# A change to a kernel

A Trainium2 kernel in raw Bass. Each change is traced through the code before it is run; then its result is given, and at the end why.

## The inputs

From the reference program:

~~~python
D_MODEL = 1024
BATCH = 1
SEQ = 1024
DEPTH = 1
DEC_BATCH = 8
DEC_SEQ = 4
PAST_LEN = 2048
PAGE_SIZE = 128
H_A = 8
DH_A = 64
W_A = H_A * DH_A
Q_BLOCK = 128
H_B = 8
DH_B = 64
W_B = H_B * DH_B
DECAY_LORA = 64
AAA_LORA = 64
GATE_LORA = 128
GN_EPS = 64e-5
N_GROUPS = 4
EXPERTS_PER_GROUP = 8
N_EXPERTS = N_GROUPS * EXPERTS_PER_GROUP
TOP_K_IN_GROUP = 2
D_EXPERT = 256
ROUTE_BLOCK = 256
NORM_EPS = 1e-6
FOX_COLS = 3 * W_A + H_A
RW_COLS = 3 * W_B + DECAY_LORA + AAA_LORA + GATE_LORA
GATE_COLS = 2 * D_MODEL
IN_COLS = FOX_COLS + RW_COLS + GATE_COLS
FOX_SPLITS = (W_A, 2 * W_A, 3 * W_A)
RW_SPLITS = (W_B, 2 * W_B, 3 * W_B, 3 * W_B + DECAY_LORA, 3 * W_B + DECAY_LORA + AAA_LORA)
kernel_name = "fox_rwkv7_hier_moe_step"
~~~

The reference program's inputs, by name, type and shape:

~~~text
x_prompt: float32 [1, 1024, 1024]
x_sample: float32 [8, 4, 1024]
cache_k: float32 [1, 160, 128, 8, 64]
cache_v: float32 [1, 160, 128, 8, 64]
cache_logf: float32 [1, 160, 128, 8]
page_table: int32 [8, 16]
state_wkv: float32 [1, 8, 8, 64, 64]
state_shift: float32 [1, 8, 1792]
norm_mix: float32 [1, 1024]
w_in: float32 [1, 1024, 5384]
b_f: float32 [1, 8]
mu_rw: float32 [1, 1792]
w0: float32 [1, 512]
w2: float32 [1, 64, 512]
a0: float32 [1, 512]
a2: float32 [1, 64, 512]
g2: float32 [1, 128, 512]
k_k: float32 [1, 512]
k_a: float32 [1, 512]
r_k: float32 [1, 8, 64]
lnx_w: float32 [1, 512]
lnx_b: float32 [1, 512]
p_a: float32 [1, 512, 1024]
p_b: float32 [1, 512, 1024]
w_o: float32 [1, 1024, 1024]
norm_ffn: float32 [1, 1024]
w_grp: float32 [1, 1024, 4]
w_exp: float32 [1, 1024, 32]
we_gate: float32 [1, 32, 1024, 256]
we_up: float32 [1, 32, 1024, 256]
we_down: float32 [1, 32, 256, 1024]
norm_final: float32 [1024]
~~~

## The kernel

This version passes the check below. Parts that the changes do not touch are left out, as marked.

~~~python
from contextlib import ExitStack, contextmanager
from itertools import accumulate
import numpy as np
import concourse.bass as bass
from concourse import mybir
P = 128
D = 1024
KD = D // P
SEQ, NB, TS = 1024, 8, 4
NS = NB * TS
NT = SEQ + NS
TT = SEQ // P
NTT = TT + 1
H, DH, W = 8, 64, 512
HP = H // 2
PAST, PAGE = 2048, 128
NPG = PAST // PAGE
NE, GR, EPG, DE = 32, 4, 8, 256
R = 96
EARLY = 2
FIN_ROWS = 224
RW = 3 * W + 64 + 64 + 128
FOX = 3 * W + H
C = 64
NCH = SEQ // C
GATE_N, GATE_RING = NT // 3, 3
SUB = 32
# ... lines 28 to 50 left out
X = mybir.AxisListType.X
# ... lines 52 to 54 left out
VEC_AT, _n = {}, 0
# ... lines 56 to 59 left out
def shape_constants():
# ... lines 61 to 71 left out
    row, key = np.arange(P), np.arange(NS)
# ... lines 73 to 90 left out
CONST_AT, _n = {}, 0
# ... lines 92 to 99 left out
        self.sem, self.n = sem, 0
    def done(self, ins):
        ins.then_inc(self.sem, 1)
        self.n = self.n + 1
# ... lines 104 to 108 left out
def build(nc, a, upto=99):
    with ExitStack() as ctx:
        e = Shared()
        e.nc, e.a, e.ctx = nc, a, ctx
        e.sems, spare = {}, []
        def sem(name):
            if name not in e.sems:
                e.sems[name] = spare.pop() if spare else nc.alloc_semaphore(name=name)
            return e.sems[name]
        e.sem = sem
        e.sb = lambda name, shape, dt=F32: ctx.enter_context(nc.sbuf_tensor(name, shape, dt))
# ... lines 120 to 127 left out
        e.ones = e.sb("ones", [P, SEQ])
# ... lines 129 to 139 left out
        e.gate_d = dram("gate_rows", (2 * KD + HP, P, NT))
# ... lines 141 to 151 left out
        for n, stage in enumerate(STAGES):
            if n <= upto:
                stage(e)
            if n + 1 < len(STAGES):
                done = list(e.sems.values())
                e.sems.clear()
                spare.extend(nc.alloc_semaphore(name=f"stage{n + 1}_{x}") for x in range(SEMAPHORES[n + 1]))
                nc.clear_and_free_semaphores(done)
@contextmanager
def memory(e):
    with ExitStack() as ctx:
        sb = lambda name, shape, dt=F32: ctx.enter_context(e.nc.sbuf_tensor(name, shape, dt))
        ps = lambda name, shape, dt=F32: ctx.enter_context(e.nc.psum_tensor(name, shape, dt))
# ... lines 165 to 182 left out
def stage_fox(e):
    nc, a, sem = e.nc, e.a, e.sem
    N3 = NT // 3
    st = e.steps["dve"]
# ... lines 187 to 215 left out
    with memory(e) as (sb, ps), nc.Block() as block:
# ... lines 217 to 219 left out
        table, index = sb("table", [P, NB * NPG], I32), sb("page_index", [P, NB * NPG], I32)
# ... lines 221 to 229 left out
        spare = v_tok[:].rearrange("p t n -> p (t n)")
# ... lines 231 to 254 left out
        early = [(e.oaT.rearrange("p h n -> p (h n)")[:, NT:NT + 6 * W].rearrange("p (i n) -> p i n", n=W), 6),
# ... lines 256 to 296 left out
        def _(sp):
# ... lines 298 to 327 left out
            for t in range(NTT):
# ... lines 329 to 334 left out
                if t == 5:
                    sp.wait_ge(c_stored, 16)
                    for s in range(2):
                        sp.dma_start(ckb[:, 0, s], e.c_rows[s:s + 1, :].to_broadcast([P, SEQ])).then_inc(ck_loaded[0], 16)
# ... lines 339 to 344 left out
            sp.dma_start(a["logf_out"][0:SEQ, :].rearrange("(t p) h -> p t h", p=P), logf_tok[:, 0:TT, :]).then_inc(stored, 16)
            sp.dma_start(a["logf_out"][SEQ:NT, :], logf_tok[0:NS, TT, :]).then_inc(stored, 16)
            sp.wait_ge(stored, 16 * (NTT + 2))
            for s in range(2):
                sp.dma_start(ckb[:, 1, s], e.c_rows[2 + s:3 + s, :].to_broadcast([P, SEQ])).then_inc(ck_loaded[1], 16)
# ... lines 350 to 358 left out
            for b, used in ((0, 30), (1, 30), (2, 31), (3, 31)):
                sp.wait_ge(pages_used, used)
                sp.dma_start(e.xnT[:, 2 * b:2 * b + 2], e.xn_d[:, 2 * b:2 * b + 2]).then_inc(e.xn_back[b], 16)
        @block.gpsimd
        def _(pool):
# ... lines 364 to 375 left out
            pool.dma_start(table[:], a["page_table"].to_broadcast([P, NB * NPG])).then_inc(table_loaded, 16)
# ... lines 377 to 384 left out
            pool.tensor_scalar(index[:], table[:], float(PAGE), e.c("token")[:, 0:1], ALU.mult, ALU.add).then_inc(index_set, 1)
# ... lines 386 to 406 left out
        def _(pe):
# ... lines 408 to 602 left out
            def values(g, n):
# ... lines 604 to 641 left out
        def _(act):
# ... lines 643 to 674 left out
            act.activation(ex, ex, ACT.Ln, bias=e.ones[0:H, 0:1]).then_inc(ln_ready, 1)
            for t in range(1, NTT):
                keep_values(t)
            def weigh(u, s):
                p, t = UNITS_A[u]
                n, at = (t + 1) * P, (2 * p + s) * TT + t
                act.wait_ge(biased, 2 * u + s + 1)
                act.activation(prob[:, u % 2, s, 0:n], prob[:, u % 2, s, 0:n], ACT.Exp, scale=-1.0,
                               bias=stat[:, u % 2, s, 0:1], accum_out=e.sums[:, at:at + 1]).then_inc(exped, 1)
# ... lines 684 to 693 left out
            for u in range(NU):
# ... lines 695 to 702 left out
                if u % TT == 1 and 1 <= u // TT < HP - 1:
                    p = u // TT + 1
                    act.wait_ge(biased, 2 * TT * (p - 1))
# ... lines 706 to 713 left out
        def _(dve):
            dve.memset(e.ones[:], 1.0).then_inc(ones_set, 1)
# ... lines 716 to 738 left out
            dve.tensor_copy(spread[0:NS, TT], rstd[0:NS, TT:NTT].to_broadcast([NS, P])).then_inc(spread_set, 1)
# ... lines 740 to 834 left out
            def keys(g, n):
# ... lines 836 to 848 left out
                if n == CHUNKS - 1:
# ... lines 850 to 856 left out
                    dve.tensor_reduce(stat_d[:, 9:10], stat_d[:, 0:9], X, ALU.min).then_inc(d_biased, 1)
            def values(g, n):
# ... lines 859 to 888 left out
def stage_rwkv_front(e):
    nc, a, sem = e.nc, e.a, e.sem
# ... lines 891 to 912 left out
    st = e.steps["dve"]
# ... lines 914 to 918 left out
    with memory(e) as (sb, ps), nc.Block() as block:
# ... lines 920 to 922 left out
        last = sb("shift_last", [P, 14, NB + 1])
        t0, t2, t3, t4 = (sb(f"rw_t{n}", [P, NT]) for n in (0, 2, 3, 4))
# ... lines 925 to 935 left out
        def _(sp):
# ... lines 937 to 949 left out
            for n in range(3, len(ORDER) + GATES // 2):
                sp.wait_ge(made, 2 * (n - 1))
                sp.dma_start(w[:, n % 2], a["w_in"][8 + ORDER[n] if n < len(ORDER) else 22 + n - len(ORDER)]).then_inc(w_loaded[n % 2], 16)
                if n < 3 + NTT:
                    sp.dma_start(e.y2_d.rearrange("(u p x) (h d) -> u p (x h) d", p=P, x=2, h=2)[n - 3],
                                 e.const[:, 0:512].unsqueeze(1).to_broadcast([P, 4, 512])).then_inc(y2_filled, 16)
# ... lines 956 to 963 left out
            def store_gate(h):
                j, at = h // 2, slice(h % 2 * HN, h % 2 * HN + HN)
                sp.wait_ge(gate_kept, h + 1)
                sp.dma_start(e.gate_d[j, :, at], (t3, t0)[j][:, at]).then_inc(gate_stored, 16)
# ... lines 968 to 976 left out
            sp.dma_start(a["shift_out"], last[:]).then_inc(stored, 16)
# ... lines 978 to 1055 left out
        def _(act):
            for u in range(NU):
# ... lines 1058 to 1064 left out
                if u in at_z:
# ... lines 1066 to 1069 left out
                    act.activation(quarters(t0[:]), banks, ACT.Sigmoid, bias=e.v("w0")[:, p:p + 1]).then_inc(sg, 1)
# ... lines 1071 to 1109 left out
        def _(dve):
            sums_turned.settle(dve)
            dve.reciprocal(over_sums[:], qp[0:H * TT, 0, 0:P]).then_inc(kept_sums, 1)
# ... lines 1113 to 1117 left out
            def shift(n, d):
# ... lines 1119 to 1122 left out
                dve.tensor_copy(last[:, j, 1:], u[:, SEQ + TS - 1:NT:TS]).then_inc(last_kept, 1)
# ... lines 1124 to 1132 left out
            spare = e.alpha[:, HP - 1], e.beta[:, HP - 1]
# ... lines 1134 to 1137 left out
            for p in range(HP):
# ... lines 1139 to 1157 left out
                dve.tensor_tensor(t1[:, m], t3[:, m], t0[:, m], ALU.subtract).then_inc(cum_ready, 1)
# ... lines 1159 to 1189 left out
def stage_rwkv_scan(e):
    nc, a, sem = e.nc, e.a, e.sem
# ... lines 1192 to 1203 left out
    with memory(e) as (sb, ps), nc.Block() as block:
# ... lines 1205 to 1208 left out
        state, grown = sb("state_t", [P, HP, C]), sb("state_grown", [P, HP, C])
# ... lines 1210 to 1213 left out
        blocks, spare = sb("t_blocks_sb", [P, SUB, SUB]), sb("t_spare", [P, SUB // 2, SUB])
# ... lines 1215 to 1234 left out
        def _(sp):
# ... lines 1236 to 1239 left out
            for n, (kind, x) in enumerate(UNITS):
                if n == len(UNITS) - 1:
                    sp.wait_ge(q["state_ready"], NCH + 1)
                    sp.dma_start(a["wkv_prompt"], state[:]).then_inc(stored, 16)
                sp.wait_ge(q["unit_kept"], n + 1)
                if n == last_gain:
                    sp.dma_start(e.mix_first, a["p_ab"][0, :, 0:HP]).then_inc(e.mix_first_loaded, 16)
                j, third = divmod(x, 3)
                row, r = (j if kind == "gate" else 2 * KD + j), n % GATE_RING
                sp.dma_start(e.gate_d[row, :, third * GATE_N:(third + 1) * GATE_N], gate[:, r]).then_inc(gate_stored[r], 16)
# ... lines 1250 to 1255 left out
        def _(pool):
# ... lines 1257 to 1264 left out
            def store_blocks(g):
# ... lines 1266 to 1269 left out
                for y in range(2):
                    pool.wait_ge(turned, 2 * g + y + 1)
                    for x, b, at in quarters:
                        pool.dma_start(to(1, x, b)[:, y * SUB // 2:(y + 1) * SUB // 2], spare[at]).then_inc(turned_stored, 16)
# ... lines 1274 to 1473 left out
        def _(dve):
            st = e.steps["dve"]
            dve.memset(state[:], 0.0).then_inc(q["state_ready"], 1)
            product = spare[:].rearrange("p i j -> p (i j)")
            def solve(g):
# ... lines 1479 to 1490 left out
                for y in range(2):
# ... lines 1492 to 1494 left out
                    dve.tensor_copy(spare[:], half).then_inc(turned, 1)
                    yield
            def mask_grams(c, b):
# ... lines 1498 to 1500 left out
                dve.tensor_tensor(rt[:, b].rearrange("p y k h n -> p (y k h) n"),
                                  grams_p[:].rearrange("p y k h x n -> p (y k h) x n")[:, :, 0],
                                  e.c("upper_diag").unsqueeze(1).to_broadcast([P, 8, C]), ALU.mult).then_inc(q["kept_g"], 1)
# ... lines 1504 to 1507 left out
            def new_state(c):
                dve.wait_ge(q["made_s"], c + 1)
                dve.tensor_tensor(by_class(grown[:]), by_class(state[:]), s_p, ALU.add).then_inc(q["state_add"], 1)
# ... lines 1511 to 1514 left out
            def centre(c):
                dve.wait_ge(q["made_o"], c + 1)
                dve.reduce_sum(stat[:, 0].rearrange("p (y h) -> p y h", y=2), o_p, X).then_inc(q["gn_sum"], 1)
# ... lines 1518 to 1523 left out
                dve.reduce_sum(stat[:, 1], sqr[:], X).then_inc(q["gn_var"], 1)
            def normalise(c):
# ... lines 1526 to 1528 left out
                dve.tensor_tensor(sqr[:], cent[:], stat[:, 3].unsqueeze(2).to_broadcast([P, HP, C]),
# ... lines 1530 to 1555 left out
def stage_mix(e):
    nc, a, sem = e.nc, e.a, e.sem
    st = e.steps["dve"]
    WA = 5
# ... lines 1560 to 1562 left out
    e.late = e.mix_mem.enter_context(nc.sbuf_tensor("late", [P, KD * (NT + D + GR + NE)], F32))
    e.mixedT = e.late[:, 0:KD * NT].rearrange("p (k n) -> p k n", k=KD)
    e.wo = e.late[:, KD * NT:KD * (NT + D)].rearrange("p (k n) -> p k n", k=KD)
    e.wr = e.late[:, KD * (NT + D):].rearrange("p (k n) -> p k n", k=KD)
    e.select = e.mix_mem.enter_context(nc.sbuf_tensor("select", [P, NS], F32))
    next_loaded, table_zero, gain_loaded, table_set = (sem("wo_loaded"), sem("table_zero"), sem("rs_gain_loaded"),
                                                       sem("table_set"))
    wa_loaded, wb_loaded = [sem(f"mix_wa_loaded{b}") for b in range(WA)], sem("mix_wb_loaded")
# ... lines 1571 to 1573 left out
    made, gated, summed, used = sem("mix_made"), sem("mix_gated"), sem("mix_summed"), sem("mix_used")
    ob_ready = sem("mix_ob_ready")
    state_loaded, state_done, stored = sem("rs_state_loaded"), sem("rs_state_done"), sem("rs_stored")
# ... lines 1577 to 1585 left out
    with memory(e) as (sb, ps), nc.Block() as block:
        wa, wb = sb("mix_wa", [P, WA, HP, P]), sb("mix_wb", [P, KD, HP, P])
        gate = sb("mix_gate", [P, 2, NT])
        gain = sb("rs_gain", [P, HP, NT])
        part = sb("mix_part", [P, 2, HN])
        parts = sb("mix_sample_parts", [P, 512])
        empty = sb("empty", [P, NE * e.CAP // P * 4], I32)
        spare = e.xnT.rearrange("p k n -> p (k n)")
        state = spare[:, 0:2048].rearrange("p (h b v) -> p h b v", h=HP, b=NB)
        uv_m = spare[:, 2048:4096].rearrange("p (h b v) -> p h b v", h=HP, b=NB)
        by_token = lambda x: spare[:, 4096 + 256 * x:4352 + 256 * x].rearrange("p (h v) -> p h v", h=HP)
        by_feature = lambda x: spare[:, 5120 + 128 * x:5248 + 128 * x].rearrange("p (h n) -> p h n", h=HP)
        xs, cur, uv, bg = (by_token(x) for x in range(4))
        rb, al, xt, oT, cent, sq, rstd = (by_feature(x) for x in range(7))
        gs = spare[:, 6192:6704].rearrange("p (r n) -> p r n", n=NS)
# ... lines 1601 to 1609 left out
        heads = [(p, s, slice(64 * s, 64 * s + 64)) for p in range(HP) for s in range(2)]
        low = lambda s: slice(64 * s, 64 * s + NS)
        high = lambda s: slice(64 * s + NS, 64 * s + 64)
# ... lines 1613 to 1635 stand in the diff
            sp.wait_ge(table_set, 16)
            sp.wait_ge(stored, 16)
        @block.gpsimd
# ... lines 1639 to 1641 left out
        def _(pe):
            def product(n, weights, src):
                if n >= NBK:
                    pe.wait_ge(used, n - NBK + 1)
# ... lines 1646 to 1660 left out
            def sum_parts(v):
                pe.wait_ge(select_set, 1)
                pe.wait_ge(parts_kept, v + 1)
                for j in range(HP):
                    mm = pe.matmul(sp_bank[:, v // 2, v % 2 * HP + j], parts[:, j * P:(j + 1) * P], e.select[:],
# ... lines 1666 to 1679 left out
            def from_states():
                pe.wait_ge(state_loaded, 16)
                for p in range(HP):
                    for b in range(NB):
                        at = slice(b * TS, b * TS + TS)
                        for s in range(2):
                            hs = slice(64 * s, 64 * s + 64)
                            pe.matmul(xo[hs, p, :, at], state[hs, p, b, :], e.sample[hs, p:p + 15:14, at],
# ... lines 1688 to 1724 left out
            for j in range(KD):
                if j:
                    pe.wait_ge(wa_loaded[j % WA], 16 * (j // WA + 1))
                else:
                    pe.wait_ge(e.mix_first_loaded, 16)
                if j == 3:
                    pe.wait_ge(wa_loaded[0], 16)
# ... lines 1732 to 1745 left out
            pe.wait_ge(wb_loaded, 16)
# ... lines 1747 to 1759 left out
        def _(act):
            def keep_parts(v):
# ... lines 1762 to 1764 left out
                act.copy(parts[:], parts_p[:]).then_inc(parts_kept, 1)
# ... lines 1766 to 1776 left out
        def _(dve):
# ... lines 1778 to 1805 left out
            def mask_uv():
                dve.wait_ge(u_ready, 8)
                dve.wait_ge(tok_kept, 3)
                for p in range(HP):
                    ins = dve.tensor_tensor(uv_m[:, p], uv[:, p].unsqueeze(1).to_broadcast([P, NB, DH]),
                                            e.c("seq").unsqueeze(2).to_broadcast([P, NB, DH]), ALU.mult)
# ... lines 1812 to 1816 left out
            def add_state(p):
                dve.wait_ge(s_made, p + 1)
                dve.tensor_tensor(state[:, p], state[:, p], (ba, bc)[p % 2][:].rearrange("p (b v) -> p b v", b=NB),
                                  ALU.add).then_inc(s_added, 1)
                dve.wait_ge(s_added, p + 1)
                dve.tensor_tensor(state[:, p], state[:, p], e.sample_decay[:, p].unsqueeze(2).to_broadcast([P, NB, DH]),
# ... lines 1823 to 1827 left out
            def finish():
                dve.wait_ge(root, 1)
                dve.wait_ge(gain_loaded, 16)
# ... lines 1831 to 1836 left out
                for p in range(HP):
                    ob = e.obT[:, p, SEQ:NT]
                    ins = dve.scalar_tensor_tensor(ob, ob, e.v("lnx_b")[:, p:p + 1], gain[:, p, SEQ:NT], ALU.add, ALU.mult)
                ins.then_inc(obs_ready, 1)
            def branch_a(n):
# ... lines 1842 to 1844 left out
                dve.tensor_tensor(e.mixedT[:, j, at:at + HN], gate[:, j % 2, at:at + HN], banks[n % NBK][:],
                                  ALU.mult).then_inc(used, 1)
            def branch_b(n):
# ... lines 1848 to 1853 left out
                dve.tensor_tensor(part[:, m % 2], gate[:, j % 2, at:at + HN], banks[n % NBK][:], ALU.mult).then_inc(used, 1)
                dve.wait_ge(used, n + 1)
# ... lines 1856 to 1860 left out
            for n in range(2 * KD):
                branch_a(n)
                if n in (4, 5, 6, 7):
                    p = n - 4
                    dve.wait_ge(gain_loaded, 16)
                    ob = e.obT[:, p, 0:SEQ]
                    dve.scalar_tensor_tensor(ob, ob, e.v("lnx_b")[:, p:p + 1], gain[:, p, 0:SEQ], ALU.add,
# ... lines 1868 to 1898 left out
            dve.wait_ge(summed, 2 * KD)
            st.then(dve, dve.tensor_tensor(ps_s, gs[:, KD:], sp_bank[:, 1], ALU.mult))
            st.then(dve, dve.tensor_tensor(mixed_s, mixed_s, ps_s, ALU.add))
# ... lines 1902 to 1911 stand in the diff
FINALS = tuple((HALF_ROWS * i, HALF_ROWS) for i in range(2 * (GR - 1))) + tuple(
    (at, P) for at in range(FIN_ROWS * (GR - 1), NT, P))
N_EARLY = 2 * (GR - 1)
BUFFER_OF = (0, 1, 2, 3, 4, 5, 0, 1, 6)
N_BUFFERS = 7
def stage_experts(e):
    nc, a, sem = e.nc, e.a, e.sem
    st = e.steps["dve"]
    NW, NG, TILES = 4, NE // 4, NE * R // P
    NL = NW - EARLY
    BATCHES = ((0, 4), (4, 7), (7, NTT))
# ... lines 1923 to 1926 left out
    x1_stored, h_turned, hT_ready, logits_made, logits_kept = (sem("x1_stored"), sem("h_turned"), sem("hT_ready"),
                                                              sem("logits_made"), sem("logits_kept"))
    r_exp_in, r_exped, r_exp2_in, r_exped2, m_ready, ranked = (sem("r_exp_in"), sem("r_exped"), sem("r_exp2_in"),
                                                              sem("r_exped2"), sem("r_m_ready"), sem("r_ranked"))
# ... lines 1931 to 1937 stand in the diff
    made_gu, silu, acted, a_turned, aT_ready = (sem(f"moe_{n}") for n in ("made_gu", "silu", "acted", "a_turned", "aT_ready"))
    made_y, y_ready = sem("moe_made_y"), sem("moe_y_ready")
    count_set, order_ready, ordered, final_loaded = (sem("count_set"), sem("order_ready"), sem("ordered"),
# ... lines 1941 to 1944 left out
    more = {n: sem(f"more_{n}") for n in ("ent gathered loaded turned hT_act hT_dve made_gu silu acted a_turned aT_ready "
                                          "made_y y_ready scattered go").split()}
    with memory(e) as (sb, ps), nc.Block() as block:
        wgu_early, wd_early = sb("wgu", [P, EARLY, KD, 2 * DE]), sb("wd", [P, EARLY, 2, D])
        wgu_late = e.late[:, 0:NL * KD * 2 * DE].rearrange("p (u k n) -> p u k n", u=NL, k=KD)
        wd_late = e.late[:, NL * KD * 2 * DE:NL * 6 * D].rearrange("p (u k n) -> p u k n", u=NL, k=2)
        wgu = [wgu_early[:, u] for u in range(EARLY)] + [wgu_late[:, u] for u in range(NL)]
        wd = [wd_early[:, u] for u in range(EARLY)] + [wd_late[:, u] for u in range(NL)]
        x = e.late[:, NL * 6 * D:(NL * 6 + NW) * D].rearrange("p (u n) -> p u n", u=NW)
        ent = sb("moe_ent", [P, TILES, 4], I32)
        wo, wr = e.wo, e.wr
        spare = e.obT[:].rearrange("p h n -> p (h n)")
        rhT = spare[:, 2 * D:4 * D].rearrange("p (b k n) -> p b k n", b=2, k=KD)
        y = spare[:, 0:NW * D].rearrange("p (u n) -> p u n", u=NW)
        junk = e.beside_x1[:, 0:D]
        first = e.beside_x1[:, D:2 * D].rearrange("p (c n) -> p c n", c=2)
        hT = e.beside_x1[:, 0:2 * D].rearrange("p (d k n) -> p d k n", d=2, k=KD)
        act_g, act = (e.beside_x1[:, 2 * D + b * 2 * DE:2 * D + (b + 1) * 2 * DE].rearrange("p (d n) -> p d n", d=2)
                      for b in range(2))
        over_x1 = e.x1.rearrange("p t d -> p (t d)")
        pairs_of = lambda v, n: [v[:, b * 2 * D:(b + 1) * 2 * D].rearrange("p (j d) -> p j d", j=2) for b in range(n)]
        fy = (pairs_of(over_x1, 4) + pairs_of(wgu_early[:, 0].rearrange("p k n -> p (k n)"), 2)
              + pairs_of(x.rearrange("p u n -> p (u n)"), 1))
        gain = over_x1[:, 8 * D:9 * D]
# ... lines 1969 to 1976 left out
        el, cand, o1, o2, both, tmp = (n9(n) for n in "el cand o1 o2 both tmp".split())
        prev = sb("r_prev", [P, NTT + 1, NE])
        s = sb("r_small", [P, 16, NTT])
# ... lines 1980 to 1989 stand in the diff
        hp = ps("h_p", [P, 2, 512])
        lp = ps("lg_p", [P, 512])
        rp = ps("rank_p", [P, 512])
        turned_p = hp[:].rearrange("p c (k n) -> p (c k) n", n=P)
        yp, gu, ap = xp[0], [xp[1][:, b] for b in range(2)], lp
        weight = lambda t: ent[:, t, 2:3].bitcast(F32)
        scale = lambda t: ent[:, t, 3:4].bitcast(F32)
# ... lines 1997 to 2000 left out
        def gather_rows(pool, out, token, done):
            pool.indirect_dma_start(out=out, out_offset=None, in_=e.x1_d, in_offset=bass.IndirectOffsetOnAxis(ap=token, axis=0),
                                    bounds_check=NTT * P - 1, oob_is_err=False).then_inc(done, 16)
        def scatter_rows(pool, src, row, done):
            pool.indirect_dma_start(out=e.y2_d, out_offset=bass.IndirectOffsetOnAxis(ap=row, axis=0), in_=src, in_offset=None,
# ... lines 2006 to 2040 left out
        def high_half(eng, d, n, done):
            gain_t = e.v("norm_ffn")[:, half:].unsqueeze(2).to_broadcast([P, half, n])
# ... lines 2043 to 2059 left out
        def _(sp):
# ... lines 2061 to 2063 left out
            sp.dma_start(first_rows[:], a["first_rows"]).then_inc(w_early, 16)
# ... lines 2065 to 2067 left out
            for t in range(NTT):
                sp.wait_ge(added, t + 1)
                sp.dma_start(e.x1_d[t * P:(t + 1) * P, :], e.x1[:, t]).then_inc(x1_stored, 16)
            for u in range(NL):
                sp.dma_start(wgu_late[:, u], a["we_gu"][EARLY + u]).then_inc(gu_loaded[EARLY + u], 16)
            for u in range(NL):
                sp.dma_start(wd_late[:, u], a["we_down"][EARLY + u]).then_inc(wd_loaded[EARLY + u], 16)
            table = e.table_d.rearrange("(g x c) k -> c x g k", x=4, c=e.CAP)
# ... lines 2076 to 2083 stand in the diff
                sp.dma_start(wgu[u], a["we_gu"][ex]).then_inc(gu_loaded[u], 16)
            def load_down(u, ex):
                sp.dma_start(wd[u], a["we_down"][ex]).then_inc(wd_loaded[u], 16)
            for g in range(1, NG):
# ... lines 2088 to 2093 left out
                if g == 1:
                    sp.wait_ge(ordered, 16 * NTT)
                    early = FIN_ROWS * (GR - 1)
                    sp.dma_start(fent[0:HALF_ROWS, 0:N_EARLY], e.order_d[0:early].rearrange("(i p) k -> p i k", p=HALF_ROWS)
                                 ).then_inc(final_loaded, 16)
                    sp.dma_start(fent[:, N_EARLY:], e.order_d[early:].rearrange("(i p) k -> p i k", p=P)).then_inc(final_loaded, 16)
                    sp.wait_ge(x1_stored, 16 * NTT)
                    sp.dma_start(gain, a["norm_final"].to_broadcast([P, D])).then_inc(final_loaded, 16)
# ... lines 2102 to 2107 left out
            def body(m, ex, r):
                sp.wait_ge(more["gathered"], 16 * m + 16)
# ... lines 2110 to 2112 left out
        @block.gpsimd
        def _(pool):
            for i, (t0, t1) in enumerate(BATCHES):
# ... lines 2116 to 2131 stand in the diff
            for t in range(NTT):
                pool.indirect_dma_start(out=e.order_d, out_offset=bass.IndirectOffsetOnAxis(ap=place_of[:, t:t + 1], axis=0),
# ... lines 2134 to 2145 left out
            for t in range(TILES):
# ... lines 2147 to 2161 left out
                scatter_rows(pool, y[:, t % NW], ent[:, t, 1:2], scattered[t % NW])
                if t + NW < TILES:
                    gather_rows(pool, x[:, t % NW], ent[:, t + NW, 0:1], gathered[t % NW])
# ... lines 2165 to 2173 left out
            def body(m, ex, r):
                pool.dma_start(more_ent[:], e.table_d[ds(ex * e.CAP + r * R, R), :]).then_inc(more["ent"], 16)
                pool.wait_ge(more["ent"], 16 * m + 16)
                pool.sem_inc(more["go"], 1)
                gather_rows(pool, x[0:R, 0], more_ent[:, 0:1], more["gathered"])
# ... lines 2179 to 2191 left out
        def _(pe):
            def out(t, part):
                if part == 0 and t >= 2:
                    pe.wait_ge(added, t - 1)
                for k in range(part * half, (part + 1) * half):
                    for c in range(2):
                        mm = pe.matmul(xp[t % 2][:, c], e.mixedT[:, k, (t - 1) * P:t * P], wo[:, k, c * 512:(c + 1) * 512],
# ... lines 2199 to 2201 left out
            def out_sample(part):
                for c in range(2):
                    if part == 0:
                        for k in range(KD):
                            at = slice(k % 4 * NS, k % 4 * NS + NS)
                            mm = pe.matmul(hp[at, c], e.mixedT[:, k, SEQ:NT], wo[:, k, c * 512:(c + 1) * 512],
                                           start=(k < 4), stop=(k >= 4))
                        mm.then_inc(first_made, 1)
                    else:
                        pe.wait_ge(first_kept[c], 1)
                        mm = pe.matmul(xp[0][0:NS, c], e.select[:], first[:, c], start=True, stop=True)
# ... lines 2213 to 2221 left out
            def logits(t):
# ... lines 2223 to 2225 left out
                for k in range(KD):
                    mm = pe.matmul(lp[:, 0:GR + NE], rhT[:, t % 2, k], wr[:, k], start=(k == 0), stop=(k == KD - 1))
                mm.then_inc(logits_made, 1)
            def rank(i):
                t0, t1 = BATCHES[i]
                at = slice(t0 * NE, t1 * NE)
                pe.wait_ge(m_ready, i + 1)
                pe.matmul(rp[:, at], e.c("before"), both[:, t0:t1].rearrange("p t e -> p (t e)"), start=True, stop=False)
                mm = pe.matmul(rp[:, at], e.ones[:, 0:P], prev[:, t0:t1].rearrange("p t e -> p (t e)"), start=False, stop=True)
                if t1 == NTT:
                    mm = pe.matmul(rp[:, 480:480 + NE], e.ones[:, 0:P], prev[:, NTT], start=True, stop=True)
# ... lines 2237 to 2251 stand in the diff
            out_sample(1)
            out(1, 1)
            turn_rows(0)
# ... lines 2255 to 2259 left out
            for t in range(2, NTT):
# ... lines 2261 to 2266 left out
                for i, (_, t1) in enumerate(BATCHES):
# ... lines 2268 to 2271 left out
            rank(len(BATCHES) - 1)
            first_entries(len(BATCHES) - 1)
            def turn(t):
                pe.wait_ge(gathered[t % NW], 16 * (t // NW + 1))
# ... lines 2276 to 2314 left out
            def body(m, ex, r):
                pe.wait_ge(more["gathered"], 16 * m + 16)
# ... lines 2317 to 2329 left out
        def _(act_e):
            def exps(i):
                t0, t1 = BATCHES[i]
                act_e.wait_ge(r_exp_in, i + 1)
                act_e.activation(gd[:, t0:t1], gd[:, t0:t1], ACT.Exp).then_inc(r_exped, 1)
                act_e.wait_ge(r_exp2_in, i + 1)
                act_e.activation(s[:, 8, t0:t1], s[:, 7, t0:t1], ACT.Exp).then_inc(r_exped2, 1)
# ... lines 2337 to 2348 left out
            act_e.activation(x.rearrange("p u (x n) -> p (u x) n", n=P), e.c("ident").unsqueeze(1).to_broadcast([P, NW * KD, P]),
                             ACT.Copy, scale=0.0).then_inc(x_zero, 1)
# ... lines 2351 to 2362 left out
            for t in range(TILES):
# ... lines 2364 to 2367 left out
                if t == 0:
                    act_e.wait_ge(first_ent, 2)
# ... lines 2370 to 2382 left out
        def _(dve):
# ... lines 2384 to 2390 left out
            st.done(dve.memset(nowhere[:, 0:2], NOWHERE / P))
            st.done(dve.memset(nowhere[:, 2:4], 0.0))
            do(dve.memset(prev[:, 0], 0.0))
            def add(t):
# ... lines 2395 to 2397 left out
                dve.tensor_tensor(e.x1[0:n, t], e.x1[0:n, t], xp[t % 2][0:n].rearrange("p c n -> p (c n)"),
                                  ALU.add).then_inc(added, 1)
            def norm(t):
                dve.wait_ge(h_turned, t + 1)
                dve.tensor_tensor(rhT[:, t % 2], turned_p, e.v("norm_ffn").unsqueeze(2).to_broadcast([P, KD, P]),
# ... lines 2403 to 2409 left out
            def choose_group(i):
                t0, t1 = BATCHES[i]
                n, b = t1 - t0, slice(t0, t1)
                G, E = lg[:, b, 0:GR], lg[:, b, GR:]
                w4 = lambda v: v.unsqueeze(2).to_broadcast([P, n, GR])
                by_group = lambda v: v.rearrange("p t (g k) -> p (t g) k", g=GR)
                wide = lambda v: v.rearrange("p t g -> p (t g)").unsqueeze(2).to_broadcast([P, n * GR, EPG])
                dve.wait_ge(logits_kept, t1)
                do(dve.reduce_max(s[:, 0, b], G, X))
                dve.tensor_tensor(gd[:, b], G, w4(s[:, 0, b]), ALU.subtract).then_inc(r_exp_in, 1)
                do(dve.tensor_tensor(eq[:, b], G, w4(s[:, 0, b]), ALU.is_equal))
                do(dve.scalar_tensor_tensor(eq[:, b], eq[:, b], -99.0, e.c("expert_id")[:, 0:GR].unsqueeze(1).to_broadcast([P, n, GR]),
                                            ALU.mult, ALU.add))
                do(dve.tensor_reduce(s[:, 1, b], eq[:, b], X, ALU.min))
# ... lines 2424 to 2426 left out
                do(dve.tensor_tensor(by_group(el[:, b]), by_group(el[:, b]), wide(ohg[:, b]), ALU.mult))
                do(dve.tensor_tensor(by_group(el[:, b]), by_group(el[:, b]), wide(bias4[:, b]), ALU.add))
            def first_largest(i, at, onehot):
                t0, t1 = BATCHES[i]
                n, b = t1 - t0, slice(t0, t1)
                w32 = lambda v: v.unsqueeze(2).to_broadcast([P, n, NE])
                do(dve.reduce_max(s[:, at, b], el[:, b], X))
                do(dve.tensor_tensor(cand[:, b], el[:, b], w32(s[:, at, b]), ALU.is_equal))
                do(dve.scalar_tensor_tensor(cand[:, b], cand[:, b], -99.0, e.c("expert_id").unsqueeze(1).to_broadcast([P, n, NE]),
                                            ALU.mult, ALU.add))
                do(dve.tensor_reduce(s[:, at + 1, b], cand[:, b], X, ALU.min))
                do(dve.tensor_tensor(onehot[:, b], cand[:, b], w32(s[:, at + 1, b]), ALU.is_equal))
            def choose_experts(i):
                t0, t1 = BATCHES[i]
                b = slice(t0, t1)
# ... lines 2442 to 2445 left out
                if t0 == 0:
# ... lines 2447 to 2450 left out
                for t in range(t0, t1):
                    do(dve.tensor_tensor(prev[:, t + 1], prev[:, t], both[:, t], ALU.add))
                dve.sem_inc(m_ready, 1)
            def weigh(i):
                b = slice(*BATCHES[i])
                dve.wait_ge(r_exped, i + 1)
                do(dve.reduce_sum(s[:, 2, b], gd[:, b], X))
                do(dve.reciprocal(s[:, 2, b], s[:, 2, b]))
                dve.wait_ge(r_exped2, i + 1)
                do(dve.tensor_scalar(s[:, 9, b], s[:, 8, b], 1.0, None, ALU.add))
                do(dve.reciprocal(s[:, 9, b], s[:, 9, b]))
                do(dve.scalar_tensor_tensor(s[:, 9, b], s[:, 9, b], 2.0, s[:, 2, b], ALU.mult, ALU.mult))
                do(dve.tensor_tensor(s[:, 10, b], s[:, 9, b], s[:, 8, b], ALU.mult))
                for j, at in enumerate((4, 6)):
                    st.done(dve.tensor_copy(values[:, b, j, 2], s[:, 9 + j, b]))
                    st.done(dve.tensor_copy(values[:, b, j, 3], stat[:, 2, b]))
                    do(dve.tensor_scalar(s[:, at, b], s[:, at, b], 99.0, float(e.CAP), ALU.add, ALU.mult))
            def place(i):
                t0, t1 = BATCHES[i]
                b, first_tile = slice(t0, t1), slice(0, 1)
                rank = rp[:, t0 * NE:t1 * NE].rearrange("p (t e) -> p t e", t=t1 - t0)
# ... lines 2472 to 2474 left out
                else:
                    dve.wait_ge(ent_made, i)
                for j, (o, at) in enumerate(((o1, 4), (o2, 6))):
                    do(dve.tensor_tensor(tmp[:, b], o[:, b], rank, ALU.mult))
                    do(dve.reduce_sum(s[:, 11 + j, b], tmp[:, b], X))
                    do(dve.tensor_tensor(s[:, 11 + j, b], s[:, 11 + j, b], s[:, at, b], ALU.add))
# ... lines 2481 to 2499 stand in the diff
                do(dve.reduce_sum(in_group, total[:, 0:NE].rearrange("p (g k) -> p g k", g=GR), X))
                do(dve.tensor_scalar(in_group, in_group, 0.5, None, ALU.mult))
                do(dve.tensor_tensor_scan(upto, e.ones[:, 0:GR], in_group, 0.0, ALU.mult, ALU.add))
                st.done(dve.tensor_tensor(begin, upto, in_group, ALU.subtract))
                do(dve.tensor_tensor(total[:, NE:NE + GR - 1], e.c("early_rows"), upto[:, 0:GR - 1], ALU.subtract))
                do(dve.reduce_max(total[:, NE + GR - 1:], total[:, 0:NE + GR - 1], X))
                dve.tensor_copy(e.count[:], total[0:1, NE + GR - 1:]).then_inc(count_set, 1)
                do(dve.reduce_sum(gd[:].rearrange("p t g -> p (t g)"), rp[:, 0:NTT * NE].rearrange("p (q k) -> p q k", k=EPG), X))
                do(dve.scalar_tensor_tensor(gd[:], gd[:], 0.5, begin.unsqueeze(1).to_broadcast([P, NTT, GR]), ALU.mult, ALU.add))
                do(dve.tensor_tensor(gd[:], gd[:], ohg[:], ALU.mult))
                do(dve.reduce_sum(s[:, 15], gd[:], X))
# ... lines 2511 to 2513 left out
            dve.tensor_copy(first[:, 0], hp[:, 0]).then_inc(first_kept[0], 1)
            add(0)
            for t in range(NTT):
# ... lines 2517 to 2523 stand in the diff
                if t + 1 < NTT:
                    add(t + 1)
                keep_logits(t)
# ... lines 2527 to 2537 stand in the diff
                dve.wait_ge(turned, t + 1)
                after(dve, made_gu, t - 1)
# ... lines 2540 to 2552 left out
            def finish(i, b, roots, inverses, outs, k):
# ... lines 2554 to 2557 left out
                dve.scalar_tensor_tensor(fy[b][0:n, 1], fy[b][0:n, 0], fstat[0:n, 2, i:i + 1], gain[0:n], ALU.mult,
# ... lines 2559 to 2562 left out
            for t in range(TILES):
# ... lines 2564 to 2572 left out
                if t == 0:
                    dve.wait_ge(first_ent, 2)
# ... lines 2575 to 2609 left out
SEMAPHORES = (100, 33, 44, 44, 102)
STAGES = [stage_fox, stage_rwkv_front, stage_rwkv_scan,
          stage_mix, stage_experts]
def layout(inputs):
    f = {n: np.asarray(v) for n, v in inputs.items()}
    a = {}
    prompt, sample = f["x_prompt"].reshape(SEQ, D), f["x_sample"].reshape(NS, D)
    a["x"] = np.concatenate([sample, np.zeros((P - NS, D), np.float32), prompt])
# ... lines 2618 to 2622 left out
    wf = np.zeros((KD, P, NS), np.float32)
    wf[:, :, :H] = w[:, 3 * W:FOX].reshape(KD, P, H)
    a["w_f"] = np.ascontiguousarray(wf.transpose(1, 0, 2))
    vec = np.zeros((P, NVEC), np.float32)
    for name, n in VEC_FIELDS:
        src = f[{"mu": "mu_rw"}.get(name, name)].reshape(-1)
        at = VEC_AT[name][0]
# ... lines 2630 to 2667 left out
def kernel(**inputs):
# ... lines 2669 to 2680 left out
    state = o["wkv_prompt"].reshape(2, DH, HP, DH).transpose(2, 0, 3, 1).reshape(1, 1, H, DH, DH)
# ... lines 2682 to 2686 left out
~~~

## The check

Each version is built for the chip and then run in the instruction-level simulator with its race detector on. The run must end, and the outputs must be finite and agree with the reference within bounds. A version can fail by a data race, a semaphore race, a deadlock, NaN or inf, wrong values, a read of memory that it has not written, or a refusal by the build. The simulator fills memory that was never written with NaN and refuses most reads of bytes that still belong to an earlier tile.

## Change 1, to the kernel above

~~~diff
--- before.py
+++ after.py
@@ -1613,23 +1613,32 @@
         flat = lambda x: x.rearrange("p h n -> p (h n)")
         @block.sync
         def _(sp):
-            for r in range(2 * KD):
-                j, g = r % KD, r // KD
-                if r >= 2:
-                    sp.wait_ge(used, 2 * (r - 1))
-                if g == 0:
-                    sp.dma_start(wa[:, r % WA], a["p_ab"][j, :, 0:HP]).then_inc(wa_loaded[r % WA], 16)
+            def load_a(j):
+                sp.dma_start(wa[:, j % WA], a["p_ab"][j, :, 0:HP]).then_inc(wa_loaded[j % WA], 16)
+            def load_gate(r):
                 sp.dma_start(gate[:, r % 2], e.gate_d[r]).then_inc(g_loaded[r % 2], 16)
-                if r == 1:
-                    sp.dma_start(state, a["state"]).then_inc(state_loaded, 16)
-                    sp.dma_start(gain[:], e.gate_d[2 * KD:].rearrange("h p n -> p h n")).then_inc(gain_loaded, 16)
-                    sp.dma_start(wb[:], a["p_ab"][:, :, HP:].rearrange("j p k n -> p j k n")).then_inc(wb_loaded, 16)
-                if r == 2:
-                    sp.dma_start(e.wo[:], a["w_o"].rearrange("(k p) n -> p k n", p=P)).then_inc(next_loaded, 16)
-                    sp.dma_start(e.wr[:], a["w_route"]).then_inc(next_loaded, 16)
+            load_gate(0)
+            load_a(1)
+            load_gate(1)
+            load_a(2)
+            sp.dma_start(state, a["state"]).then_inc(state_loaded, 16)
+            load_a(3)
+            sp.dma_start(gain[:], e.gate_d[2 * KD:].rearrange("h p n -> p h n")).then_inc(gain_loaded, 16)
+            load_a(0)
+            load_a(4)
+            for r in range(2, 2 * KD):
+                sp.wait_ge(used, 2 * (r - 1))
+                if WA <= r < KD:
+                    load_a(r)
+                load_gate(r)
                 if r == 3:
                     sp.wait_ge(table_zero, 1)
                     sp.dma_start(e.table_d.rearrange("(p n) c -> p (n c)", p=P), empty[:]).then_inc(table_set, 16)
+                if r == 5:
+                    sp.dma_start(wb[:], a["p_ab"][:, :, HP:].rearrange("j p k n -> p j k n")).then_inc(wb_loaded, 16)
+                if r == KD:
+                    sp.dma_start(e.wo[:], a["w_o"].rearrange("(k p) n -> p k n", p=P)).then_inc(next_loaded, 16)
+                    sp.dma_start(e.wr[:], a["w_route"]).then_inc(next_loaded, 16)
             sp.wait_ge(state_done, HP)
             sp.dma_start(a["wkv_sample"], state).then_inc(stored, 16)
             sp.wait_ge(next_loaded, 32)
@@ -1902,10 +1911,10 @@
 ENTRIES = ((0, 0, R, 0, 0), (0, 96, 32, 1, 0), (1, 0, 64, 1, 32), (1, 64, 64, 2, 0), (2, 0, 32, 2, 64), (2, 32, R, 3, 0))
 PIECES = (((0, 32, 0), (32, 32, 0), (64, 32, 0), (96, 32, 1)), ((0, 64, 1), (64, 64, 2)),
           ((0, 32, 2), (32, 32, 3), (64, 32, 3), (96, 32, 3)))
-FIRST_ROWS = np.zeros((P, 2 * P), np.float32)
+FIRST_ROWS = np.zeros((P, P), np.float32)
 for _t, _at, _n, _x, _row in ENTRIES:
-    if _t < 2:
-        FIRST_ROWS[:, _t * P + _at:_t * P + _at + _n] = _x * NT + _row + np.arange(_n)
+    if _t < 1:
+        FIRST_ROWS[:, _at:_at + _n] = _x * NT + _row + np.arange(_n)
 NOWHERE, MADE_AT = 4096, 288
 MORE = ((0, 32, 0), (32, 32, 0), (64, 32, 0))
 HALF_ROWS = FIN_ROWS // 2
@@ -1931,7 +1940,7 @@
     ent_ready, entered, w_early, x_zero = sem("ent_ready"), sem("entered"), sem("moe_w_early"), sem("moe_x_zero")
     picked, ent_made, first_ent = sem("rows_picked"), sem("first_ent_made"), sem("first_ent")
     first_made, first_kept = sem("wo_first_made"), [sem(f"wo_first_kept{c}") for c in range(2)]
-    ent_third, ent_later = sem("ent_third_loaded"), sem("ent_later_loaded")
+    ent_second, ent_later = sem("ent_second_loaded"), sem("ent_later_loaded")
     gu_loaded, wd_loaded = ([sem(f"{n}_loaded{b}") for b in range(NW)] for n in ("gu", "wd"))
     gathered, scattered = ([sem(f"moe_{n}{b}") for b in range(NW)] for n in ("gathered", "scattered"))
     turned, hT_act, hT_dve = (sem(f"moe_{n}") for n in ("turned", "hT_act", "hT_dve"))
@@ -1980,10 +1989,10 @@
         slot = sb("slot", [P, NTT, 2], I32)
         place_of = sb("sorted_place", [P, NTT], I32)
         rent = sb("ent", [P, NTT, 2, 4], I32)
-        first_rows = sb("first_rows", [P, 2 * P])
+        first_rows = sb("first_rows", [P, P])
         values, nowhere = sb("ent_values", [P, NTT, 2, 4]), sb("ent_nowhere", [P, 4])
-        first_sum = sb("first_ent_sum", [P, 2, 4])
-        hot = spare[:, 0:2 * D].rearrange("p (j t n) -> p j t n", j=2, t=4)
+        first_sum = sb("first_ent_sum", [P, 4])
+        hot = spare[:, 0:D].rearrange("p (j t n) -> p j t n", j=2, t=4)
         total = sb("r_total", [P, NE + GR])
         groups = sb("r_groups", [P, 3, GR])
         xp = [ps(f"x1_p{b}", [P, 2, 512]) for b in range(2)]
@@ -2076,8 +2085,11 @@
             by_group = ent[:].rearrange("p (g i) k -> p g i k", i=3)
             sp.wait_ge(entered, 16 * 2 * NTT)
             for i, at, n, x4, row in ENTRIES:
+                if i == 1:
+                    sp.dma_start(by_group[at:at + n, 0, i, :], table[row:row + n, x4, 0]).then_inc(ent_second, 16)
+            for i, at, n, x4, row in ENTRIES:
                 if i == 2:
-                    sp.dma_start(by_group[at:at + n, 0, i, :], table[row:row + n, x4, 0]).then_inc(ent_third, 16)
+                    sp.dma_start(by_group[at:at + n, 0, i, :], table[row:row + n, x4, 0]).then_inc(ent_later, 16)
             for i, at, n, x4, row in ENTRIES:
                 sp.dma_start(by_group[at:at + n, 1:, i, :], table[row:row + n, x4, 1:]).then_inc(ent_later, 16)
             def load_gate_up(u, ex):
@@ -2116,16 +2128,17 @@
                 pool.wait_ge(ent_ready, i + 1)
                 for t in range(t0, t1):
                     for j in range(2):
+                        if t == TT - 1 and j == 1:
+                            pool.wait_ge(x1_stored, 16 * NTT)
+                            pool.wait_ge(x_zero, 1)
+                            pool.wait_ge(first_ent, 1)
+                            gather_rows(pool, x[:, 0], ent[:, 0, 0:1], gathered[0])
                         pool.indirect_dma_start(out=e.table_d, out_offset=bass.IndirectOffsetOnAxis(ap=slot[:, t, j:j + 1], axis=0),
                                                 in_=rent[:, t, j], in_offset=None, bounds_check=NE * e.CAP - 1,
                                                 oob_is_err=False).then_inc(entered, 16)
-            pool.wait_ge(x1_stored, 16 * NTT)
-            pool.wait_ge(x_zero, 1)
-            pool.wait_ge(first_ent, 1)
-            for t in range(2):
-                gather_rows(pool, x[:, t], ent[:, t, 0:1], gathered[t])
-            pool.wait_ge(ent_third, 32)
-            pool.wait_ge(ent_later, 16 * len(ENTRIES))
+            pool.wait_ge(ent_second, 32)
+            gather_rows(pool, x[:, 1], ent[:, 1, 0:1], gathered[1])
+            pool.wait_ge(ent_later, 16 * 2 + 16 * len(ENTRIES))
             for t in range(2, NW):
                 gather_rows(pool, x[:, t], ent[:, t, 0:1], gathered[t])
             pool.wait_ge(order_ready, 1)
@@ -2237,15 +2250,15 @@
                 mm.then_inc(ranked, 1)
             def first_entries(i):
                 t0, t1 = BATCHES[i]
-                pe.wait_ge(picked, 2 * i + 2)
-                for u in range(2):
-                    at = rp[:, MADE_AT + 4 * (2 * i + u):MADE_AT + 4 * (2 * i + u) + 4]
-                    if i == 0:
-                        pe.matmul(at, e.ones[:, 0:P], nowhere[:], start=True, stop=False)
+                last = t1 == NTT
+                at = xp[0][:, 0, 0:4] if last else rp[:, MADE_AT + 4 * i:MADE_AT + 4 * i + 4]
+                if i == 0:
+                    pe.matmul(at, e.ones[:, 0:P], nowhere[:], start=True, stop=False)
+                for j in range(2):
+                    pe.wait_ge(picked, 2 * i + 1 + (j if last else 1))
                     for t in range(t0, t1):
-                        for j in range(2):
-                            mm = pe.matmul(at, hot[:, j, t - t0, u * P:(u + 1) * P], values[:, t, j],
-                                           start=(i > 0 and t == t0 and j == 0), stop=(t == t1 - 1 and j == 1))
+                        mm = pe.matmul(at, hot[:, j, t - t0], values[:, t, j],
+                                       start=(i > 0 and t == t0 and j == 0), stop=(t == t1 - 1 and j == 1))
                 mm.then_inc(ent_made, 1)
             out_sample(0)
             out(1, 0)
@@ -2481,19 +2494,23 @@
                     if t0 == 0:
                         do(dve.scalar_tensor_tensor(s[:, 11 + j, first_tile], s[:, 11 + j, first_tile], e.c("is_sample"),
                                                     e.c("beyond"), ALU.mult, ALU.add))
-                    dve.tensor_tensor(hot[:, j, 0:t1 - t0], first_rows[:].unsqueeze(1).to_broadcast([P, t1 - t0, 2 * P]),
-                                      s[:, 11 + j, b].unsqueeze(2).to_broadcast([P, t1 - t0, 2 * P]),
+                    dve.tensor_tensor(hot[:, j, 0:t1 - t0], first_rows[:].unsqueeze(1).to_broadcast([P, t1 - t0, P]),
+                                      s[:, 11 + j, b].unsqueeze(2).to_broadcast([P, t1 - t0, P]),
                                       ALU.is_equal).then_inc(picked, 1)
                     st.done(dve.tensor_copy(slot[:, b, j], s[:, 11 + j, b]))
                     st.done(dve.tensor_copy(rent[:, b, j, 2:4].bitcast(F32), values[:, b, j, 2:4]))
                 st.settle(dve)
                 dve.sem_inc(ent_ready, 1)
+            def add_entries():
+                early = len(BATCHES) - 1
+                dve.wait_ge(ent_made, early)
+                parts = rp[:, MADE_AT:MADE_AT + 4 * early].rearrange("p (i x) -> p x i", i=early)
+                do(dve.reduce_sum(first_sum[:], parts, X))
             def keep_entries():
                 dve.wait_ge(ent_made, len(BATCHES))
-                parts = rp[:, MADE_AT:MADE_AT + 8 * len(BATCHES)].rearrange("p (i x) -> p x i", i=len(BATCHES))
-                do(dve.reduce_sum(first_sum[:].rearrange("p u k -> p (u k)"), parts, X))
-                dve.tensor_copy(ent[:, 0:2, 0:2], first_sum[:, :, 0:2]).then_inc(first_ent, 1)
-                dve.tensor_copy(ent[:, 0:2, 2:4].bitcast(F32), first_sum[:, :, 2:4]).then_inc(first_ent, 1)
+                do(dve.tensor_tensor(first_sum[:], first_sum[:], xp[0][:, 0, 0:4], ALU.add))
+                dve.tensor_copy(ent[:, 0, 0:2], first_sum[:, 0:2]).then_inc(first_ent, 1)
+                dve.tensor_copy(ent[:, 0, 2:4].bitcast(F32), first_sum[:, 2:4]).then_inc(first_ent, 1)
             def sort_tokens():
                 in_group, upto, begin = (groups[:, n] for n in range(3))
                 do(dve.tensor_copy(total[:, 0:NE], rp[:, 480:480 + NE]))
@@ -2517,7 +2534,6 @@
                 norm(t)
                 for i, (_, t1) in enumerate(BATCHES):
                     if t == t1 + 1:
-                        weigh(i)
                         place(i)
                     if t == t1:
                         choose_experts(i)
@@ -2527,11 +2543,14 @@
                 for i, (_, t1) in enumerate(BATCHES):
                     if t == t1 - 1 < NTT - 1:
                         choose_group(i)
+                    if t == t1:
+                        weigh(i)
             end = len(BATCHES) - 1
             choose_group(end)
             choose_experts(end)
             weigh(end)
             place(end)
+            add_entries()
             keep_entries()
             sort_tokens()
             def high(t):
~~~

### Trace

1. Hunks in order.
- Mix `sp`: `wa` slots 1, 2, 3, 0, 4 load up front. `gate` 0 and 1, `state` and `gain` also load there. `wb` moves to r = 5, `wo`/`wr` to r = 8.
- `FIRST_ROWS` shrinks to [P, P], tile 0 only.
- `ent_third` becomes `ent_second`.
- `first_rows`, `first_sum` and `hot` are halved.
- `sp`: tile 1 entries go by DMA on `ent_second`; tile 2 entries move to `ent_later`.
- `pool`: the gather of tile 0 moves inside the last scatter batch; tile 1 waits on `ent_second`.
- PE `first_entries`: the last batch goes to `xp[0]`, `picked` waits sit inside j, and the `nowhere` matmul comes before them.
- DVE: narrower `hot`, new `add_entries`, changed `keep_entries`, and `weigh` moved to the end of trip t == t1.

2. Mix weights. Can load 5 overwrite `wa[:, 0]` or mix its count with load 0? `load_a(5)` follows `sp.wait_ge(used, 8)`. Eight `used` increments need products j = 0..3, and PE at j = 3 waits `wa_loaded[0]` for 16. Load 0 has therefore landed, and j = 5 waits for 32. Load 6 follows used 10, so slot 1 (j = 1) is free. Load 7 follows used 12, so slot 2 is free. Slots 3 and 4 are loaded once, with waits of 16. The counts close.

3. Mix gates and late loads. `load_gate(2)` waits used 2 and `load_gate(15)` waits used 28, as in the old formula. `wb` at r = 5 needs used 8 and `table_zero`. Its PE wait stands after the j loop head, and gates through r = 7 need only used 12. No cycle appears among the printed waits. `wo` and `wr` fill parts of `e.late` separate from `mixedT`, and `sp.wait_ge(next_loaded, 32)` remains before the end. `gain` and `state` still load before their waits.

4. Row constants. ENTRIES with _t = 0 are (0,0,96,0,0) and (0,96,32,1,0). They fill columns 0:96 and 96:128, all 128. `hot` is 2*4*128 = 1024 = D elements, below `rhT` at 2D. The broadcast shapes [P, n, P] match `hot[:, j, 0:n]`.

5. `ent` writers. Tile 0 comes from DVE. Tile 1 has two DMAs, so `ent_second` reaches 32, as waited. Tile 2 gives 32 on `ent_later` and the six group loads give 96, so 128 equals `16 * 2 + 16 * 6`. Who orders the ACT and DVE reads of `ent[:, 1]`? Pool waits for 32 before gathering tile 1, PE waits `gathered[1]`, and DVE waits `turned`. The printed chain covers DVE; ACT's full waits for tile 1 are left out.

6. Pool order. The gather comes at t = 7, j = 1, in the batch (7, 9). It needs `x1_stored` 144, `x_zero` and `first_ent` 1. The `x1_stored` DMAs depend on `added`, not on `entered`. `first_ent` comes from `keep_entries`, whose inputs are PE results and no scatter of this batch. `place` raises `ent_ready` before `keep_entries`. The 18 scatters still give `entered` 288. The waits before `x_zero` on ACT are left out. No printed cycle.

7. `weigh` moved. For batch 0 it runs in DVE trip 4, after `choose_experts(0)` in that same trip, and `place(0)` runs in trip 5, after it. `s[:, 4]` and `s[:, 6]` are scaled before `place` reads them. It waits `r_exped`, fed by `choose_group(0)` in trip 3. Where ACT calls `exps` is left out, so a cycle cannot be shown.

8. The last batch on PE. `at` is `xp[0][:, 0, 0:4]`. `picked` is awaited at 5 for j = 0 and at 6 for j = 1. While PE multiplies `hot[:, 0]`, DVE reads `rank` from `rp` for j = 1. The banks differ, so this is clean. `out(8)` also used `xp[0]`, but `rank(2)` waits `m_ready` 3, which DVE raises after add(8). `yp` later overwrites `xp[0]`. That product depends on the gather of tile 0, which depends on `first_ent`, which follows the DVE read. Closed.

9. The first batch on PE. Formerly `pe.wait_ge(picked, 2 * i + 2)` stood before every matmul of `first_entries`. Now, for i = 0, `pe.matmul(at, e.ones[:, 0:P], nowhere[:], start=True, stop=False)` comes first. Is `nowhere` written by then? The DVE memsets precede `m_ready`, which `rank(0)` awaits, and the `do` steps between them use the same step counter. The data read appears safe.

10. Same matmul, bank side. `at` is `rp[:, 288:292]`. DVE `place(0)` reads `rank = rp[:, 0:128]` in `tensor_tensor(tmp[:, b], o[:, b], rank, ALU.mult)`, once for each j. Both use one 2 KiB bank and all four quadrants. The Trainium skill (PSUM page) says any two engines on one bank and quadrant at once collide, even at disjoint columns. What keeps the matmul off these reads? The old answer was `picked` at 2, raised after both rank reads. That wait now follows the matmul.

11. Can another wait replace it? `place(0)` stands in DVE trip 5, after norm(5) and before add(6) and keep_logits(5). PE would need to have awaited a DVE increment made after those reads, such as `added` 7 or the trip 5 logits copy. `rank(0)` awaits `m_ready` 1, raised in trip 4. `out(t, 0)` awaits `added` t - 1, so out(5) reaches only add(3) and out(6) only add(4). The exact trip of `first_entries(0)` and the waits of `logits` and `turn_rows` are left out. After the loop only the last batch is visibly called, and batch 1 ends at t1 = 7 while t stops at 8. A common offset in the `for i` loop is thus at most 1, putting `first_entries(0)` at t = 5 or earlier. Of the visible waits, none orders it behind `place(0)`. A left-out wait or a separate call could.

12. The remaining DVE code. `add_entries` waits `ent_made` 2 and reads `rp[:, 288:296]` while PE is at most in `xp[0]`. `keep_entries` waits for 3 and adds SBUF to PSUM, with one PSUM input, which is legal. The batch sums 0, 1 and 2 are complete: `nowhere` once, batch 1 started at t = 4, batch 2 at t = 7. The result is unchanged.

13. Weighing. The mix reorder, counts, shapes and the `xp[0]` reuse close. The remaining fault is the hoisted `nowhere` matmul, an engine write into bank `rp` while DVE may be reading ranks there, with its one visible guard moved behind it. It rests partly on the unprinted call position. The forecast leans to a PSUM bank conflict in batch 0.

Verdict before the run: it fails with a data race (chance of passing: 46 in 100).

### Result

The version passed the check. It also gave the right result on a Trainium2 chip.

## Why change 1 passed

A near version failed with a data race:

~~~text
RaceCondition: Single-core race (core 0)
READ(first_ent_sum) without proper synchronization with prior op WRITE(first_ent_sum) which is DVE instruction #1186, but this READ is only synchronized with DVE instructions through #1185.
Prior Instruction I-15443 : DVE TensorReduce wait:S[stage4_77]>=2 out=[dt.float32@first_ent_sum_set:[[4, 128], [1, 4]]] in=[dt.float32@rank_p_set+288:[[512, 128], [1, 4], [4, 2]]] op=AluOpType.add axis=AxisListType.X  update:S[dve_steps]++1
[cut]
~~~

From that version to this one:

~~~diff
--- before.py
+++ after.py
@@ -2506,5 +2506,5 @@
                 dve.wait_ge(ent_made, early)
                 parts = rp[:, MADE_AT:MADE_AT + 4 * early].rearrange("p (i x) -> p x i", i=early)
-                st.done(dve.reduce_sum(first_sum[:], parts, X))
+                do(dve.reduce_sum(first_sum[:], parts, X))
             def keep_entries():
                 dve.wait_ge(ent_made, len(BATCHES))
~~~

The easiest place to break was the partial sum passed between two DVE instructions. `add_entries` writes `first_sum` from `rp[:, MADE_AT:MADE_AT + 4 * early]`, and the first compute line of `keep_entries` reads it back as an input beside `xp[0][:, 0, 0:4]`. Between them stands only `dve.wait_ge(ent_made, len(BATCHES))`, a PE count that says nothing of the DVE write.

The passing version wraps the reduction in `do(...)`; the near version had `st.done(...)`. The printed body of `done` only increments the step semaphore and its count. The near run reported that the READ of `first_ent_sum` was synchronized only through DVE instruction #1185, while the TensorReduce was #1186. Its `update:S[dve_steps]++1` shows the increment was there; what was missing was a wait for it. So `do` evidently also waits, though its definition is left out.

The rule comes from the message and the Trainium skill's VectorE page: program order on DVE does not make a same-engine read-after-write safe. The following `do(dve.tensor_tensor(first_sum[:], ...))` likewise covers the two copies into `ent`. In the kernel before the change, one `do(dve.reduce_sum(...))` stood directly before those copies.

The trace in hindsight. Step 12 went wrong by omission. It checked `ent_made`, banks and operand legality for `add_entries` and `keep_entries`, but never asked what orders the write of `first_sum` before its read. `do(dve.reduce_sum(first_sum[:], parts, X))`, against the nearby `st.done(...)` lines, would have closed it.

Steps 9 to 11 and 13 turned the hoisted `nowhere` matmul into the forecast. Step 11 inferred a position for `first_entries(0)` from an assumed common offset in the loop and found no visible guard, yet admitted that a wait or separate call could exist. Missing evidence of order became a lean to failure. The run reported no conflict there; what orders that matmul behind the rank reads is not printed, and the simulator pass by itself says nothing about the chip, where only a right result was reported.

Step 8's order for `xp[0]` holds: `choose_experts(end)` raises `m_ready` after every `add`, and `rank(2)` waits for it.

To carry over. When a change splits one DVE computation into two that pass a partial result through SBUF, check for a wait or an explicit drain that covers the first one's completion before the second reads it; a step increment alone, or a wait on a PE count that says nothing of that write, does not supply it.
